# A change to a kernel

A Trainium2 kernel in raw Bass. Each change is traced through the code before it is run; then its result is given, and at the end why.

## The inputs

From the reference program:

~~~python
D_MODEL = 1024
BATCH = 1
SEQ = 1024
DEPTH = 1
DEC_BATCH = 8
DEC_SEQ = 8
PAST_LEN = 1024
PAGE_SIZE = 128
HEAD_DIM = 64
NSA_HEADS = 8
NSA_KV_HEADS = 2
NSA_GROUP = NSA_HEADS // NSA_KV_HEADS
CMP_BLOCK = 32
CMP_STRIDE = 16
CMP_HIDDEN = 2 * HEAD_DIM
SEL_BLOCK = 64
N_SELECT = 16
WINDOW = 512
FOX_HEADS = 8
N_BUCKETS = 32
MAX_DISTANCE = 128
D_FF = 2816
CONV_W = 3
PLE_DIM = 256
Q_BLOCK = 128
ALPHA = (2.0 * DEPTH) ** 0.25
BETA = (8.0 * DEPTH) ** -0.25
LN_EPS = 1e-5
NSA_Q_W = NSA_HEADS * HEAD_DIM
NSA_KV_W = NSA_KV_HEADS * HEAD_DIM
NSA_GATE_W = NSA_HEADS * 3
FOX_W = FOX_HEADS * HEAD_DIM
IN_SPLITS = (NSA_Q_W, 6 * NSA_KV_W, NSA_GATE_W, FOX_W, FOX_W, FOX_W, FOX_HEADS, D_MODEL, D_MODEL)
D_IN = sum(IN_SPLITS)
kernel_name = "hybrid_nsa_fox_decoder_step"
~~~

The reference program's inputs, by name, type and shape:

~~~text
x_prompt: float32 [1, 1024, 1024]
x_sample: float32 [8, 8, 1024]
p_prompt: float32 [1, 1, 1024, 256]
p_sample: float32 [1, 8, 8, 256]
cache_fox_kv: float32 [1, 80, 128, 2, 8, 64]
cache_fox_logf: float32 [1, 80, 128, 8]
cache_nsa_kv: float32 [1, 80, 128, 4, 2, 64]
state_nsa_win: float32 [1, 8, 512, 2, 2, 64]
state_ffn_conv: float32 [1, 8, 2, 2816]
page_table: int32 [8, 8]
w_in: float32 [1, 1024, 4896]
b_forget: float32 [1, 8]
nsa_cmp_pe: float32 [1, 2, 32, 64]
nsa_cmp_w1: float32 [1, 2, 32, 64, 128]
nsa_cmp_w2: float32 [1, 2, 128, 64]
rel_bias: float32 [32, 8]
w_branch_a: float32 [1, 512, 1024]
w_branch_b: float32 [1, 512, 1024]
w_out: float32 [1, 1024, 1024]
ln1_g: float32 [1, 1024]
ln1_b: float32 [1, 1024]
ln2_g: float32 [1, 1024]
ln2_b: float32 [1, 1024]
w_ffn_up: float32 [1, 1024, 2816]
w_ffn_gate: float32 [1, 1024, 2816]
ffn_conv_w: float32 [1, 3, 2816]
ffn_conv_b: float32 [1, 2816]
w_ffn_down: float32 [1, 2816, 1024]
w_ple: float32 [1, 256, 1024]
w_ple_gate: float32 [1, 1024, 1024]
~~~

## The kernel

This version passes the check below. Parts that the changes do not touch are left out, as marked.

~~~python
from contextlib import ExitStack
import concourse.bass as bass
from concourse import mybir
F32 = mybir.dt.float32
I32 = mybir.dt.int32
ALU = mybir.AluOpType
ACT = mybir.ActivationFunctionType
P = 128
D = 1024
KD = D // P
T = 1024
NREQ, TQ = 8, 8
# ... lines 13 to 17 left out
RP = NT * P
NTP = T // P
# ... lines 20 to 23 left out
WINDOW = 512
# ... lines 25 to 32 left out
FLOOR = 1.0e29
# ... lines 34 to 42 left out
CMP, SLC, WIN, FOX = 0, 1, 2, 3
# ... lines 44 to 68 left out
class EarlyLayout:
    def __init__(self, arena):
# ... lines 71 to 84 left out
        self.bias_slc = view(arena, 0, 2, 2, T)
        self.bias_fox, self.diag_fox, self.causal = view(arena, 4224, 2, 2, T), view(arena, 8320, 2, 4, P), view(arena, 9344, P)
        self.probs, self.probs_cmp = view(arena, 9472, 3, 2, T), view(arena, 15616, 2, 2, 64)
        self.fkT, self.fv = view(arena, 15872, 4, T), view(arena, 19968, NTP, FW)
        self.kcT, self.vc = view(arena, 24064, 64), view(arena, 24128, P, rows=64)
        self.nmax, self.sums = view(arena, 24256, 4, 2, 2), view(arena, 24272, 4, 2)
        self.bias_win = view(arena, 25088, 2, 2, WINDOW + P)
        self.keyT, self.v_slc, self.v_win = view(arena, 27648, 2, T), view(arena, 29696, NTP, P), view(arena, 30720, NTP, P)
def query_place(keep, kind, g):
    place = keep.qfT if kind == FOX else keep.qT
    return place[:, g, 0:KD * P].rearrange("p (k n) -> p k n", k=KD)
def query_weights(eng, keep, io, g):
    w_in = io["w_in"][0].rearrange("(k p) f -> p k f", p=P)
    for kvh in range(NKVH):
        c = C_NQ + kvh * NG * HD + g * HD
        eng.dma_start(query_place(keep, SLC, g)[:, :, kvh * HD:(kvh + 1) * HD], w_in[:, :, c:c + HD]).then_inc(keep.wn_in[g], 16)
    eng.dma_start(query_place(keep, FOX, g), w_in[:, :, C_FQ + g * P:C_FQ + (g + 1) * P]).then_inc(keep.wf_in[g], 16)
def slc_bias(eng, at, io, turn, there):
    for j in range(2):
        for half in range(2):
            eng.dma_start(at.bias_slc[:, half, j, :], bias_tile(io, half * NG + 2 * turn + j, False, P - T, P, T)).then_inc(there[j], 16)
# ... lines 106 to 113 left out
def project_rows(k, keep, io):
# ... lines 115 to 174 left out
    def rows_tensor(pe):
# ... lines 176 to 186 left out
        def two_pieces(i, low, high):
            t0, m = tiles[i]
            for c in range(KD):
                for n, q in ((low, 0), (high, HD)):
# ... lines 191 to 270 left out
def bias_tile(io, h, masked, first, rows, width):
    row = io["bias_rows"][h if isinstance(h, int) else bass.ds(h, 1)]
    return bass.AP(row.tensor, row.offset + (NDIST if masked else 0) + DIST0 + first, [[2 * NDIST - 1, rows], [1, width]])
def load_compressor(eng, io, cw, there):
    for kv in range(2):
        eng.dma_start(cw.w1[:, kv], io["nsa_cmp_w1"][0, kv].rearrange("(l two) d k -> (two d) l k", two=2)).then_inc(there, 16)
        eng.dma_start(cw.w2[:, kv], io["nsa_cmp_w2"][0, kv]).then_inc(there, 16)
        eng.dma_start(cw.pe[:, kv], io["nsa_cmp_pe"][0, kv].rearrange("(l two) d -> (two d) l", two=2), allow_slow_non_contiguous=True).then_inc(there, 16)
# ... lines 279 to 296 left out
def prepare_prompt(k, keep, io, rows):
# ... lines 298 to 300 left out
    with ExitStack() as local:
# ... lines 302 to 322 left out
        def _(sp):
# ... lines 324 to 333 left out
            src = io["o_nsa_kv"][0:T, 0:256].rearrange("(r q two) (c d) -> r two q c d", q=P, two=2, d=HD)
# ... lines 335 to 343 left out
            for b in range(NREQ):
                sp.dma_start(past[b * 8:(b + 1) * 8, PAST:PAST + TQ],
                             bass.AP(io["o_logf"].tensor, (T + b * TQ) * 8, [[1, 8], [8, TQ]]), allow_slow_non_contiguous=True).then_inc(new_in, 16)
# ... lines 347 to 364 left out
        def _(pe):
            rows_tensor(pe)
            def queries(g, first, kind, there, ready, saved):
                pe.wait_ge(there, 32 if kind == SLC else 16)
                if g:
                    pe.wait_ge(saved, g)
                for b, (t0, n) in enumerate(BLOCKS):
                    for c in range(KD):
                        mm = pe.matmul(ps[:, first + b, 0:n], query_place(keep, kind, g)[:, c, :], keep.xT[:, c, t0:t0 + n],
                                       start=(c == 0), stop=(c == KD - 1))
                mm.then_inc(ready, 1)
            def nsa(g):
                queries(g, 4, SLC, keep.wn_in[g], nsa_ready, nsa_saved)
            def fox(g):
                queries(g, 1, FOX, keep.wf_in[g], fox_ready, fox_saved)
# ... lines 380 to 414 left out
        def _(act):
            rows_scalar(act)
            def save(g):
                act.wait_ge(nsa_ready, g + 1)
                nc.scalar.activation(keep.qT[:, g, 0:726].rearrange("p (b n) -> p b n", b=2), ps[:, 4:6, 0:363], ACT.Copy, scale=SCALE)
                nc.scalar.activation(keep.qT[:, g, 726:R], ps[:, 6, 0:R - 726], ACT.Copy, scale=SCALE).then_inc(nsa_saved, 1)
# ... lines 421 to 423 left out
            nc.scalar.activation(ln[:], e[:], ACT.Ln, bias=1.0).then_inc(act_done, 1)
# ... lines 425 to 430 left out
            save(0)
# ... lines 432 to 438 left out
            save(1)
            save(2)
            act.wait_ge(hid_ready, 1)
            act.wait_ge(pb_saved, 1)
            for kv in range(2):
                nc.scalar.activation(cw.hid[:, kv].rearrange("p h n -> p (h n)"),
                                     ps[:, HIGH, kv * 2 * CMP_N:(kv + 1) * 2 * CMP_N], ACT.Gelu_apprx_tanh,
                                     bias=keep.cmp_bias[:, kv:kv + 1]).then_inc(hid_saved, 1)
            save(3)
        @block.vector
        def _(dve):
# ... lines 450 to 455 left out
            def save(g):
                dve.wait_ge(fox_ready, g + 1)
                nc.vector.tensor_scalar(keep.qfT[:, g, 0:726].rearrange("p (b n) -> p b n", b=2), ps[:, 1:3, 0:363], SCALE, None, ALU.mult)
                nc.vector.tensor_scalar(keep.qfT[:, g, 726:R], ps[:, 3, 0:R - 726], SCALE, None, ALU.mult).then_inc(fox_saved, 1)
# ... lines 460 to 475 left out
            nc.vector.tensor_tensor(z[:], keep.ff[:], bf[:].rearrange("p (o h) -> p o h", o=1).broadcast_to([P, NT, 8]),
                                    ALU.add).then_inc(z_done, 1)
# ... lines 478 to 482 left out
            step(nc.vector.tensor_scalar(w[:], e[:], 1.0, None, ALU.add))
# ... lines 484 to 489 left out
            save(0)
            dve.wait_ge(logfT_done, 2)
            dve.wait_ge(table_set, 2)
            nc.vector.tensor_tensor_scan(neg_c[:], one[0:8].broadcast_to([8, T]), logfT[:, 0:T], 0.0, ALU.mult,
                                         ALU.subtract).then_inc(sums_done, 1)
            dve.wait_ge(cw_in, 16 * COMPRESSOR_DMAS)
            for l in range(16):
                for kv in range(2):
# ... lines 498 to 500 left out
                    elif (l, kv) != (15, 1):
                        step(nc.vector.scalar_tensor_tensor(out=acc, in0=row, scalar=weight, in1=acc, op0=ALU.mult, op1=ALU.add))
                    else:
                        nc.vector.scalar_tensor_tensor(out=acc, in0=row, scalar=weight, in1=acc, op0=ALU.mult,
                                                       op1=ALU.add).then_inc(pe_weighted, 1)
# ... lines 506 to 508 left out
            save(1)
# ... lines 510 to 513 left out
            save(2)
# ... lines 515 to 523 left out
            nc.vector.tensor_copy(keep.vc[0:CMP_N, :], ps[0:CMP_N, HIGH, HD:HD + P]).then_inc(kcvc_saved, 1)
class Pair:
    def __init__(self, n, turn, i, branch, j):
        self.n, self.turn, self.i, self.branch, self.j = n, turn, i, branch, j
        self.g = 2 * turn + j
        done = self.done = turn * NTP + TILE_ORDER.index(i)
        self.group = 4 * done + GROUPS.index(branch)
        if branch == CMP:
            self.k0, self.width = 0, 8 * i + 7
            self.slot, self.buf, self.freed = j, done % 2, self.group - 8 + 1
        else:
            big = BIG.index(branch)
            self.k0, self.width = 0, (i + 1) * P
            if branch == WIN:
                self.k0 = max(0, i - WINDOW // P) * P
                self.width = (i + 1) * P - self.k0
            self.slot = (6 * done + 2 * big + j) % 3
            self.buf = (3 * done + big) % 2
            before = GROUPS.index(BIG[big - 2]) + 4 * (done - (big < 2))
            self.freed = before + 1
        self.tiles = [(self.k0 // P + t, s, w) for t, (s, w) in enumerate(split(self.width, P))]
        self.wide = self.width > 512
        self.chunks = split(len(self.tiles), 4)
TILE_ORDER = (6, 0, 5, 1, 4, 2, 3, 7)
FIRST_TILE, LAST_TILE = TILE_ORDER[0], TILE_ORDER[-1]
ORDER = ((CMP, 0), (SLC, 0), (SLC, 1), (WIN, 0), (CMP, 1), (WIN, 1), (FOX, 0), (FOX, 1))
# ... lines 550 to 556 stand in the diff
def turn_bank(p, c, half):
    return TURN_BANKS[(2 * (TURNED_BEFORE[p.n] + c) + half) % 3]
def pair_no(turn, i, branch, j):
    return (turn * NTP + TILE_ORDER.index(i)) * 8 + ORDER.index((branch, j))
def prompt_attention(k, keep, io):
    nc, ps, bank = k.nc, k.ps, k.bank
    with ExitStack() as local:
        at = keep.early
        bias_slc, bias_win, bias_fox, diag_fox, causal = at.bias_slc, at.bias_win, at.bias_fox, at.diag_fox, at.causal
        probs, probs_cmp, nmax, sums = at.probs, at.probs_cmp, at.nmax, at.sums
        spare = keep.xT[:].rearrange("p c n -> p (c n)")
        probsT = spare[:, 0:8 * T].rearrange("p (b t h j q) -> p b t h j q", b=2, t=NTP, h=2, j=2)
        probsT_cmp = spare[:, 8 * T:9 * T].rearrange("p (b t h j q) -> p b t h j q", b=2, t=1, h=2, j=2)
        (mask_in, win_in, fox_in, scores_ready, half_max, logits_done, exp_done, guarded, inverse_ready,
         diag_ready, normed, turned_a, turned_b, saved_a, saved_b, pv_done, nsa_saved, fox_saved) = k.sems(
            "mask_in", "win_bias_in", "fox_bias_in", "scores_ready", "half_max", "logits_done",
            "exp_done", "sum_guarded", "inverse_ready", "diag_ready", "normed", "pa_turned_a", "pa_turned_b",
            "pa_saved_a", "pa_saved_b", "pv_done", "pa_nsa_saved", "pa_fox_saved")
        slc_in = keep.slc_in
        queries_ready, queries_a, queries_b = k.sems("fox3_ready", "fox3_saved_a", "fox3_saved_b")
        query_banks = TURN_BANKS
        keep.cw_in, = k.sems("cw_in_r")
        keep.k_in = k.sems(*(f"k_pages{s}_in" for s in range(4)))
        ahead = RequestLayout(keep, keep.arena)
        win_copied, zero_set = k.sems("win_copied", "zero_set")
        (keep.raw_in, keep.neg_c_in, keep.const_in, keep.filled_in, keep.queries_ready, keep.neg_c_ready) = k.sems(
            "raw_in_r", "neg_c_in", "const_in_r", "filled_in", "queries_ready", "neg_c_ready")
        def scores_at(p, half, s=0, w=None):
            base = half * 1024 + (0 if p.wide else (p.n % 2) * 512)
            return bank[:, base + s:base + s + (p.width if w is None else w)]
        def probs_of(p, half, s=0, w=None):
            return (probs_cmp if p.branch == CMP else probs)[:, p.slot, half, s:s + (p.width if w is None else w)]
        def turned_of(p):
            return (probsT_cmp if p.branch == CMP else probsT)[:, p.buf]
        block = local.enter_context(nc.Block())
        @block.sync
        def _(sp):
            sp.dma_start(causal[:], io["c_causal"]).then_inc(mask_in, 16)
            for turn in range(2):
                if turn:
                    sp.wait_ge(logits_done, 2 * pair_no(0, LAST_TILE, CMP, 1) + 2)
                    slc_bias(sp, at, io, turn, slc_in)
                if turn:
                    sp.wait_ge(logits_done, 2 * pair_no(0, LAST_TILE, WIN, 1) + 2)
                for half in range(2):
                    for j in range(2):
                        sp.dma_start(bias_win[:, half, j, :],
                                     bias_tile(io, half * NG + 2 * turn + j, True, -WINDOW, P, WINDOW + P)).then_inc(win_in, 16)
                if turn:
                    sp.wait_ge(logits_done, 2 * pair_no(0, LAST_TILE, FOX, 1) + 2)
                for half in range(2):
                    for j in range(2):
                        row = io["neg_sums"][4 * turn + 2 * j + half:4 * turn + 2 * j + half + 1, :]
                        sp.dma_start(bias_fox[:, half, j, :], bass.AP(row.tensor, row.offset, [[0, P], [1, T]])).then_inc(fox_in, 16)
                if turn == 0:
                    sp.dma_start(io["o_win_sample"][:, 0:WINDOW - TQ, :],
                                 io["state_nsa_win"][0].rearrange("b t k h d -> b t (k h d)")[:, TQ:WINDOW, :]).then_inc(win_copied, 16)
                    sp.dma_start(io["o_win_sample"][:, WINDOW - TQ:WINDOW, :],
                                 io["o_win_rows"][T:R, :].rearrange("(b t) c -> b t c", t=TQ)).then_inc(win_copied, 16)
# ... lines 616 to 635 left out
            sp.wait_ge(logits_done, 2 * pair_no(1, LAST_TILE, CMP, 1) + 2)
            compressor_weights(sp, ahead, io, keep.cw_in)
            sp.wait_ge(logits_done, 2 * pair_no(1, LAST_TILE, WIN, 1) + 2)
            for p in range(4):
                key_pages(sp, ahead, io, keep.first_ids, 0, p, keep.k_in)
            sp.wait_ge(logits_done, 2 * NPAIR)
# ... lines 642 to 644 left out
        def _(pe):
            def scores(p):
                wait_for = p.n if p.wide or (p.n and PAIRS[p.n - 1].wide) else p.n - 1
                if wait_for > 0:
                    pe.wait_ge(logits_done, 2 * wait_for)
                pieces = split(p.width)
                for s, w in pieces:
                    cols = slice(p.k0 + s, p.k0 + s + w)
                    for half in range(2):
                        rows = slice(half * HD, (half + 1) * HD)
                        q = (keep.qfT if p.branch == FOX else keep.qT)[rows, p.g, p.i * P:(p.i + 1) * P]
                        if p.branch == FOX:
                            keys = keep.fkT[rows, p.g, cols]
                        elif p.branch == CMP:
                            keys = keep.kcT[rows, cols]
                        else:
                            keys = keep.keyT[rows, 0 if p.branch == SLC else 1, cols]
                        mm = pe.matmul(scores_at(p, half, s, w), q, keys, start=True, stop=True)
                        if s + w == p.width:
                            mm.then_inc(scores_ready, 1)
            def turn(p, c):
                t0, m = p.chunks[c]
                for half, turned, saved in ((0, turned_a, saved_b), (1, turned_b, saved_a)):
                    if c == 0:
                        pe.wait_ge(normed, 2 * p.n + half + 1)
                    if TURNED_BEFORE[p.n] + c + half >= 2:
                        pe.wait_ge(saved, TURNED_BEFORE[p.n] + c + half - 1)
                    for x, (kt, s, w) in enumerate(p.tiles[t0:t0 + m]):
                        mm = pe.transpose(ps[0:w, turn_bank(p, c, half), x * P:(x + 1) * P], probs_of(p, half, s, w), keep.ident[:])
                    mm.then_inc(turned, 1)
            def weighted_values(p, part):
                last = len(p.tiles) - 1
                cut = (last + 2) // 2
                some = list(enumerate(p.tiles))[part * cut:(part + 1) * cut]
                if p.branch != FOX and not some:
# ... lines 680 to 683 left out
                done = p.done
                if p.branch == FOX:
                    if part == 0:
                        pe.wait_ge(nsa_saved, done + 1)
                    for j in (part,):
                        for x, (kt, s, w) in enumerate(p.tiles):
                            for half in range(2):
                                h = 2 * (2 * p.turn + j) + half
# ... lines 692 to 694 left out
                else:
                    if p.branch == SLC and part == 0 and done:
                        pe.wait_ge(fox_saved, done)
                    for x, (kt, s, w) in some:
                        for half in range(2):
                            v = keep.vc[0:w, :] if p.branch == CMP else (keep.v_slc if p.branch == SLC else keep.v_win)[:, kt, :]
                            mm = pe.matmul(ps[half * HD:(half + 1) * HD, 6, 0:256], v[:, half * HD:(half + 1) * HD],
                                           turned[0:w, x, half].rearrange("p j q -> p (j q)"),
                                           start=(p.branch == SLC and x == 0), stop=(p.branch == WIN and x == last))
                if part == 1 if p.branch == FOX else some[-1][0] == last:
                    mm.then_inc(pv_done, 1)
            def values_beside(n):
                for part in (1, 0):
                    q = n - 1 - part
                    if 0 <= q < NPAIR and PAIRS[q].j == 1:
                        weighted_values(PAIRS[q], part)
            def last_queries(b):
                t0, n = BLOCKS[b]
                for c in range(KD):
                    mm = pe.matmul(ps[:, query_banks[b], 0:n], query_place(keep, FOX, NG - 1)[:, c, :], keep.xT[:, c, t0:t0 + n],
                                   start=(c == 0), stop=(c == KD - 1))
                mm.then_inc(queries_ready, 1)
            pe.wait_ge(keep.wf_in[NG - 1], 16)
            scores(PAIRS[0])
            scores(PAIRS[1])
            last_queries(0)
            scores(PAIRS[2])
            last_queries(1)
# ... lines 723 to 772 stand in the diff
                nc.vector.tensor_scalar(s, s, TINY, None, ALU.max).then_inc(guarded, 1)
                dve.wait_ge(guarded, p.n + 1)
                nc.vector.reciprocal(s, s).then_inc(inverse_ready, 1)
            def save(p, c):
                t0, m = p.chunks[c]
                w = p.tiles[t0][2]
                dve.wait_ge(turned_b, TURNED_BEFORE[p.n] + c + 1)
                if c == 0 and p.j == 0 and p.freed > 0:
                    dve.wait_ge(pv_done, p.freed)
                nc.vector.tensor_copy(turned_of(p)[0:w, t0:t0 + m, 1, p.j, :],
                                      ps[0:w, turn_bank(p, c, 1), 0:m * P].rearrange("p (t q) -> p t q", t=m)).then_inc(saved_b, 1)
            def save_queries(b):
# ... lines 785 to 804 stand in the diff
                act.wait_ge(logits_done, 2 * p.n + half + 1)
                x = probs_of(p, half)
                nc.scalar.activation(x, x, ACT.Exp, bias=nmax[:, p.n % 4, half, 0:1], scale=-1.0,
                                     accum_out=sums[:, p.n % 4, half:half + 1]).then_inc(exp_done, 1)
            def save(p, c):
                t0, m = p.chunks[c]
                w = p.tiles[t0][2]
                act.wait_ge(turned_a, TURNED_BEFORE[p.n] + c + 1)
                if c == 0 and p.j == 0 and p.freed > 0:
                    act.wait_ge(pv_done, p.freed)
                nc.scalar.copy(turned_of(p)[0:w, t0:t0 + m, 0, p.j, :],
                               ps[0:w, turn_bank(p, c, 0), 0:m * P].rearrange("p (t q) -> p t q", t=m)).then_inc(saved_a, 1)
            def save_out(p):
                heads, cols = slice(2 * p.turn, 2 * p.turn + 2), slice(p.i * P, (p.i + 1) * P)
                act.wait_ge(pv_done, p.group + 1)
                if p.branch == WIN:
# ... lines 821 to 843 stand in the diff
        def _(pool):
            def set_diagonal(p):
                if p.i == FIRST_TILE:
                    pool.wait_ge(fox_in, 64 * p.turn + 64)
                if p.done % NTP >= 2:
                    pool.wait_ge(logits_done, 2 * pair_no(p.turn, TILE_ORDER[p.done % NTP - 2], FOX, 1) + 2)
                nc.gpsimd.tensor_tensor(diag_fox[:, p.done % 2], bias_fox[:, :, :, p.i * P:(p.i + 1) * P].rearrange("p h j n -> p (h j) n"),
                                        causal[:].rearrange("p (o n) -> p o n", o=1).broadcast_to([P, 4, P]),
                                        ALU.add).then_inc(diag_ready, 1)
            nc.gpsimd.memset(ahead.q_nsa, 0.0).then_inc(zero_set, 1)
            nc.gpsimd.memset(ahead.same, 0.0).then_inc(zero_set, 1)
            nc.gpsimd.memset(ahead.fox_new, NEG).then_inc(zero_set, 1)
            pool.wait_ge(zero_set, 3)
            nsa_queries(nc, keep, ahead, 0, keep.queries_ready)
            pool.wait_ge(keep.queries_ready, 4)
            pool.wait_ge(mask_in, 16)
            for p in PAIRS:
                if p.branch == WIN and p.j == 0:
                    set_diagonal(p)
                pool.wait_ge(inverse_ready, p.n + 1)
                for half in range(2):
                    x = probs_of(p, half)
                    gate = 1.0 if p.branch == FOX else keep.gates[:, p.i, half * 12 + p.g * 3 + p.branch:half * 12 + p.g * 3 + p.branch + 1]
                    nc.gpsimd.tensor_scalar(x, x, sums[:, p.n % 4, half:half + 1], gate, ALU.mult, ALU.mult).then_inc(normed, 1)
            pool.wait_ge(keep.filled_in, 32)
            pool.wait_ge(keep.neg_c_in, 16)
            pool.wait_ge(normed, 2 * NPAIR)
            nc.gpsimd.tensor_tensor(ahead.neg_c[:, PAST:PAST + 64], ahead.neg_c[:, PAST:PAST + 64], ahead.fox_new[:, 56:120],
                                    ALU.add).then_inc(keep.neg_c_ready, 1)
# ... lines 873 to 883 left out
class Layout:
    def __init__(self, keep, arena):
# ... lines 886 to 911 left out
        self.sig, self.part = at(31232, 2, 2, 363), at(32684, 2, 363)
# ... lines 913 to 919 left out
        self.up = [old(1, 1026 * e, 2 + T) for e in range(2)]
# ... lines 921 to 974 left out
class Ring:
    BANKS = (0, 1, 2)
    def __init__(self):
# ... lines 978 to 980 left out
        self.done = [sum(1 for x in self.engine[:i + 1] if x == self.engine[i]) for i in range(len(self.order))]
    def bank(self, n, name):
        return self.BANKS[self.index[n, name] % 3]
class RequestLayout:
    def __init__(self, keep, arena):
        xT = keep.xT[:].rearrange("p c n -> p (c n)")
        def cut(flat):
            spot = [0]
            def at(*shape, to=None):
# ... lines 990 to 994 left out
                part = flat[:, spot[0]:spot[0] + n]
                spot[0] += n
                if len(shape) == 1:
                    return part
                names = " ".join("abcd"[:len(shape)])
                return part.rearrange(f"p ({names}) -> p {names}", **{"abcd"[j]: s for j, s in enumerate(shape[:-1])})
# ... lines 1001 to 1010 left out
        self.bias_slc, self.slc_new = at(PAST + TQ), at(P)
        self.bias_win, self.win_new = at(WINDOW + TQ), at(P)
        self.p_slc, self.p_win = at(PAST + 64), at(WINDOW + 64)
        self.pT_win, self.pT_cmp, self.pT_slc, self.o_nsa = at(5, P), at(P), at(9, P), at(P)
        self.importance, self.pick, self.block_mask = at(17), at(16), at(16)
        self.nmax, self.part, self.sums, self.coef = at(4), at(6), at(4), at(4)
# ... lines 1017 to 1029 left out
        self.winT, self.p_cmp = at(2, WINDOW), at(64)
        self.q_fox = at(2, 2, 320)
def compressor_weights(sp, at, io, there):
    for kv in range(2):
        sp.dma_start(at.w1[:, kv], io["nsa_cmp_w1"][0, kv].rearrange("(l two) d k -> (two d) l k", two=2)).then_inc(there, 16)
# ... lines 1035 to 1042 left out
def raw_page(sp, at, io, ids, n, r, p, there):
    sp.dma_start(at.raw[(p % 2) * 64:(p % 2) * 64 + 64, r, p // 2, :, :],
                 nsa_page(io, ids[n, r, p])[:, 0:384].rearrange("(q two) c -> q two c", two=2)).then_inc(there, 16)
def nsa_queries(nc, keep, at, n, there):
    for r in range(2):
        tok = slice(T + (2 * n + r) * TQ, T + (2 * n + r + 1) * TQ)
# ... lines 1049 to 1061 left out
def request_attention(k, keep, io, arena, x_back, m_there):
# ... lines 1063 to 1086 left out
    with nc.Block() as block:
        @block.sync
        def _(sp):
# ... lines 1090 to 1099 left out
            def values(n, p):
# ... lines 1101 to 1103 left out
                elif n or p >= 4:
# ... lines 1105 to 1150 left out
            for half in range(2):
                sp.wait_ge(fox_pv, 2 * N_ - 1 + half)
                part = slice(half * 4 * RP, (half + 1) * 4 * RP)
                sp.dma_start(flat[:, part], io["x_turned"][:, part]).then_inc(x_back[half], 16)
        @block.gpsimd
        def _(pool):
            def queries(n):
                for r in range(2):
                    tok = slice(T + (2 * n + r) * TQ, T + (2 * n + r + 1) * TQ)
# ... lines 1160 to 1173 left out
            for n in range(N_ + 1):
                if 0 < n < N_:
                    pool.wait_ge(neg_c_in, 16 * n + 16)
                    nc.gpsimd.tensor_tensor(at.neg_c[:, PAST:PAST + 64], at.neg_c[:, PAST:PAST + 64],
                                            at.fox_new[:, first_of(n):first_of(n) + 64], ALU.add).then_inc(neg_c_ready, 1)
                    pool.wait_ge(neg_c_ready, n + 1)
                if n == 0:
                    pool.wait_ge(fox_logits, 1)
                    for r in range(2):
                        for h in range(8):
                            rows = slice(r * 64 + h * 8, r * 64 + h * 8 + 8)
                            pool.dma_start(at.bias_slc[rows, :], bias_tile(io, h, 0, -PAST, TQ, PAST + TQ)).then_inc(bias_in, 16)
                            pool.dma_start(at.bias_win[rows, :], bias_tile(io, h, 1, -WINDOW, TQ, WINDOW + TQ)).then_inc(bias_in, 16)
                    pool.wait_ge(bias_in, 16 * BIASES)
                    for r in range(2):
                        half = slice(r * 64, (r + 1) * 64)
                        for dst, src, w in ((at.slc_new, at.bias_slc, PAST), (at.win_new, at.bias_win, WINDOW)):
                            nc.gpsimd.tensor_copy(dst[half, 56 + 8 * r:64 + 8 * r], src[half, w:w + TQ]).then_inc(set_ready, 1)
                    pool.wait_ge(set_ready, 7)
                else:
                    pool.wait_ge(picked, n)
                    nc.gpsimd.tensor_tensor(at.p_slc[:, 0:PAST].rearrange("p (j n) -> p j n", n=SEL),
                                            at.bias_slc[:, 0:PAST].rearrange("p (j n) -> p j n", n=SEL),
                                            at.block_mask.rearrange("p (j o) -> p j o", o=1).broadcast_to([P, 16, SEL]),
                                            ALU.add).then_inc(slc_biased, 1)
# ... lines 1199 to 1202 left out
        def _(pe):
            at_entry = [0]
            def enter(n, name):
# ... lines 1206 to 1208 left out
                if e >= 3:
                    pe.wait_ge(used[ring.engine[e - 3]], ring.done[e - 3])
                return ring.BANKS[e % 3]
            def consumed(n, name):
                e = ring.index[n, name]
                pe.wait_ge(used[ring.engine[e]], ring.done[e])
            def turn(b, col, rows, src):
                kk = src.shape[0]
                return pe.transpose(ps[0:rows, b, col:col + kk], src, keep.ident[0:kk, 0:kk])
            def keys(n, p):
                pe.wait_ge(k_in[p % 4], 32 * (2 * n + p // 4 + 1))
                for r in range(2):
                    b = enter(n, f"k{p}{'ab'[r]}")
                    for c in range(4):
                        mm = turn(b, c * P, P, at.pages[:, p % 4, r, c * P:(c + 1) * P])
# ... lines 1224 to 1245 left out
            def raw_turns(n, kv):
                if kv == 0:
                    pe.wait_ge(raw_in, 256 * (n + 1))
                for par in range(2):
                    for r in range(2):
                        b = enter(n, f"raw{kv}{par}{'ab'[r]}")
                        for pp in range(4):
                            mm = turn(b, pp * P, P, at.raw[:, r, pp, par, kv * P:(kv + 1) * P])
                        mm.then_inc(ring_filled, 1)
            def slc_turns(n):
                for x in range(2):
                    for r in range(2):
                        b = enter(n, f"slc{x}{'ab'[r]}")
                        for j in range(4):
                            mm = turn(b, j * P, P, at.raw[:, r, 2 * x + j // 2, j % 2, 256:384])
                        mm.then_inc(ring_filled, 1)
            def win_turns(n):
                pe.wait_ge(win_in, 32 * (n + 1))
                for r in range(2):
                    b = enter(n, f"win{'ab'[r]}")
                    for j in range(4):
                        mm = turn(b, j * P, P, at.win[:, r, j, 0:P])
                    mm.then_inc(ring_filled, 1)
            def prob_turns(n, name, probs, tiles):
                b = enter(n, name)
                for x, j in enumerate(tiles):
                    mm = turn(b, x * P, P, probs[:, j * P:(j + 1) * P])
                mm.then_inc(ring_filled, 1)
            def new_prob_turns(n, name, probs, w):
                b = enter(n, name)
                turn(b, 0, w, probs).then_inc(ring_filled, 1)
# ... lines 1277 to 1371 left out
            for n in range(N_ + 1):
# ... lines 1373 to 1417 left out
                if late:
                    pe.wait_ge(nsa_saved, n)
                    b = enter(m, "out_nsa")
                    turn(b, 0, P, at.o_nsa).then_inc(ring_filled, 1)
# ... lines 1422 to 1443 left out
        def _(act):
            def save(n, name, dst, src):
                e = ring.index[n, name]
                assert ring.engine[e] == 0
                act.wait_ge(ring_filled, e + 1)
                nc.scalar.copy(dst, src).then_inc(ring_act, 1)
            def exps(probs, w, j, done):
                nc.scalar.activation(probs[:, 0:w], probs[:, 0:w], ACT.Exp, bias=at.nmax[:, j:j + 1], scale=-1.0,
                                     accum_out=at.sums[:, j:j + 1]).then_inc(done, 1)
# ... lines 1453 to 1461 left out
            def gelu(n, kv):
                e = ring.index[n, f"hidden{kv}"]
                act.wait_ge(ring_filled, e + 1)
                nc.scalar.activation(at.hid[:, kv, :], ps[:, ring.bank(n, f"hidden{kv}"), 0:4 * CMP_N], ACT.Gelu_apprx_tanh,
                                     bias=keep.cmp_bias[:, kv:kv + 1]).then_inc(ring_act, 1)
            for n in range(N_ + 1):
                now, late, m = n < N_, n > 0, n - 1
                for p in range(NPAGE):
# ... lines 1470 to 1475 left out
                    if late and p == 1:
                        act.wait_ge(ring_dve, ring.done[ring.index[m, "win_scores"]])
# ... lines 1478 to 1505 left out
        def _(dve):
            def save(n, name, dst, src):
                e = ring.index[n, name]
                assert ring.engine[e] == 1
                dve.wait_ge(ring_filled, e + 1)
                nc.vector.tensor_copy(dst, src).then_inc(ring_dve, 1)
            def logits(dst, scores, bias, low, init, done):
                nc.vector.tensor_tensor_reduce(dst, scores, bias, -1.0, init, ALU.add, ALU.min, low).then_inc(done, 1)
# ... lines 1514 to 1544 left out
            for n in range(N_ + 1):
                now, late, m = n < N_, n > 0, n - 1
                for p in range(NPAGE):
# ... lines 1548 to 1586 left out
                    if now and p == 5:
                        dve.wait_ge(fox_scored, NPAGE * n + 4)
                        dve.wait_ge(ring_dve, ring.done[ring.index[n, "fox_new"]])
# ... lines 1590 to 1601 left out
                if late:
# ... lines 1603 to 1611 left out
                    nc.vector.scalar_tensor_tensor(out=at.o_nsa, in0=ps[:, S0, P:2 * P], scalar=at.coef[:, 2:3], in1=at.o_nsa,
                                                   op0=ALU.mult, op1=ALU.add).then_inc(nsa_step, 1)
                    dve.wait_ge(nsa_step, 2 * n)
                    nc.vector.scalar_tensor_tensor(out=at.o_nsa, in0=ps[:, S0, 2 * P:3 * P], scalar=at.coef[:, 1:2], in1=at.o_nsa,
                                                   op0=ALU.mult, op1=ALU.add).then_inc(nsa_saved, 1)
# ... lines 1617 to 1626 left out
                if now:
# ... lines 1628 to 1652 left out
                    dve.wait_ge(ring_dve, ring.done[e])
# ... lines 1654 to 1657 left out
def trunk(k, keep, io, arena, x_back, m_there):
    nc, ps, bank = k.nc, k.ps, k.bank
    x = keep.xT
    with ExitStack() as local:
# ... lines 1662 to 1759 left out
        def _(pe):
            def turn(i, src):
                t0, m = TILES[i]
                pe.wait_ge(normed2, i + 1)
                for h in range(2):
                    if i > 6:
                        pe.wait_ge(saved2, 2 * (i - 1) + h + 1)
                    for j in range(4):
                        c = 4 * h + j
                        ins = pe.transpose(ps[:, 6 + h, j * P:j * P + m], src[0:m, c * P:(c + 1) * P], keep.ident[0:m, 0:m])
                    ins.then_inc(turned2, 1)
# ... lines 1771 to 1911 left out
        def _(act):
            def deviation(i, aggregated, std_done):
                t0, m = TILES[i]
                act.wait_ge(aggregated, i + 1)
                nc.scalar.activation(rstd[0:m, i % 2:i % 2 + 1], moments[0:m, i % 2, 1:2], ACT.Sqrt, bias=eps[0:m, :]).then_inc(std_done, 1)
            def scale(i, gain, shift, turned, saved):
                t0, m = TILES[i]
                act.wait_ge(turned, 2 * i + 2)
                for c in range(KD):
                    ins = nc.scalar.activation(x[:, c, t0:t0 + m], x[:, c, t0:t0 + m], ACT.Identity,
                                               bias=shift[:, c:c + 1], scale=gain[:, c:c + 1])
                ins.then_inc(saved, 2)
            def save(i, gain, shift, turned, saved):
                t0, m = TILES[i]
                for h in range(2):
                    act.wait_ge(turned, 2 * i + h + 1)
                    for j in range(4):
                        c = 4 * h + j
                        ins = nc.scalar.activation(x[:, c, t0:t0 + m], ps[:, 6 + h, j * P:j * P + m], ACT.Identity,
                                                   bias=shift[:, c:c + 1], scale=gain[:, c:c + 1])
                    ins.then_inc(saved, 1)
# ... lines 1933 to 1947 left out
            def lift(c2, j):
# ... lines 1949 to 1955 left out
                else:
                    nc.scalar.copy(at.up[j // 3][:, 2 + t0:2 + T], src[:, 0:T - t0])
                    nc.scalar.copy(at.up_r[j // 3][:, :, 2:2 + TQ], src[:, T - t0:n].rearrange("p (b t) -> p b t", t=TQ)).then_inc(up_saved, 1)
# ... lines 1959 to 2002 left out
        def _(dve):
            def evacuate(i, slot, product, evacuated, folded):
                t0, m = TILES[i]
                for n in range(2):
# ... lines 2007 to 2012 left out
                    else:
                        ins.then_inc(folded, 1)
                        dve.wait_ge(folded, n + 1)
                        nc.vector.tensor_tensor(r, r, ps[HD:HD + m, b, :], ALU.add).then_inc(evacuated, 1)
# ... lines 2017 to 2032 left out
            with dve.Fori(0, KD // 2) as c2:
                for j in range(6):
# ... lines 2035 to 2041 left out
                    nc.vector.tensor_tensor(mergedT[:, bass.ds(2 * c2 + j // 3, 1), t0:t0 + n].rearrange("p o n -> p (o n)"),
                                            at.part[:, 0, 0:n], at.part[:, 1, 0:n], ALU.add).then_inc(merged, 1)
# ... lines 2044 to 2107 left out
            for q, (i, n) in enumerate(UNITS):
# ... lines 2109 to 2115 left out
                else:
# ... lines 2117 to 2124 left out
                    nc.vector.tensor_tensor(g, z[:, 0, :], ps[0:m, b, :], ALU.add).then_inc(gate_folded, 1)
                    nc.vector.tensor_tensor(z[:, 1, :], z[:, 1, :], ps[0:m, b + 1, :], ALU.add).then_inc(fold_step, 1)
# ... lines 2127 to 2131 left out
                nc.vector.tensor_tensor(r, r, g, ALU.add).then_inc(y_done, 1)
        @block.gpsimd
        def _(pool):
# ... lines 2135 to 2140 left out
            for dst, row in ((at.gain1, io["ln1_g"][0]), (at.shift1, io["ln1_b"][0])):
                pool.dma_start(dst, bass.AP(row.tensor, row.offset, [[0, P], [1, D]])).then_inc(ln_in, 16)
            for dst, row in ((g1, io["ln1_g"][0]), (s1, io["ln1_b"][0]), (g2, io["ln2_g"][0]), (s2, io["ln2_b"][0])):
                pool.dma_start(dst[:], row.rearrange("(k p) -> p k", p=P), allow_slow_non_contiguous=True).then_inc(ln_in, 16)
# ... lines 2145 to 2151 left out
            def tails(c2):
                for e in range(2):
# ... lines 2154 to 2156 left out
                    nc.gpsimd.tensor_copy(at.tail[e][:, 0:2], at.up[e][:, T:T + 2]).then_inc(tail_set, 1)
                    nc.gpsimd.tensor_copy(at.tail[e][:, 2:TAIL].rearrange("p (b r) -> p b r", r=2), at.up_r[e][:, :, TQ:TQ + 2]).then_inc(tail_set, 1)
            for i, (t0, m) in enumerate(TILES):
# ... lines 2160 to 2174 left out
                nc.gpsimd.tensor_tensor(f, f, at.shift1[0:m, :], ALU.add).then_inc(full_done, 1)
# ... lines 2176 to 2191 left out
            for dst, row in ((at.gain2, io["ln2_g"][0]), (at.shift2, io["ln2_b"][0])):
                pool.dma_start(dst, bass.AP(row.tensor, row.offset, [[0, P], [1, D]])).then_inc(gb2_in, 16)
            pool.wait_ge(gb2_in, 32)
            for i, (t0, m) in enumerate(TILES):
# ... lines 2196 to 2199 left out
                nc.gpsimd.tensor_tensor(r, r, at.shift2[0:m, :], ALU.add).then_inc(full_done2, 1)
# ... lines 2201 to 2296 left out
~~~

## The check

Each version is built for the chip and then run in the instruction-level simulator with its race detector on. The run must end, and the outputs must be finite and agree with the reference within bounds. A version can fail by a data race, a semaphore race, a deadlock, NaN or inf, wrong values, a read of memory that it has not written, or a refusal by the build. The simulator fills memory that was never written with NaN and refuses most reads of bytes that still belong to an earlier tile.

## Change 1, to the kernel above

~~~diff
--- before.py
+++ after.py
@@ -550,7 +550,8 @@
 GROUPS, BIG = (SLC, CMP, WIN, FOX), (SLC, WIN, FOX)
 PAIRS = [Pair((t * NTP + y) * 8 + x, t, i, br, j)
          for t in range(2) for y, i in enumerate(TILE_ORDER) for x, (br, j) in enumerate(ORDER)]
-NPAIR, AHEAD, VALUES_BEHIND = len(PAIRS), 3, 2
+NPAIR, AHEAD = len(PAIRS), 4
+TWOS = [(PAIRS[n], PAIRS[n + 1]) for n in range(0, NPAIR, 2)]
 TURNED_BEFORE = [sum(len(q.chunks) for q in PAIRS[:n]) for n in range(NPAIR + 1)]
 FOX_SPLITS = [sum(q.branch == FOX and q.i > 0 for q in PAIRS[:n]) for n in range(NPAIR + 1)]
 TURN_BANKS = (4, 5, 7)
@@ -723,50 +724,54 @@
             last_queries(2)
             pe.wait_ge(queries_a, 1)
             pe.wait_ge(queries_b, 1)
-            for p in PAIRS:
-                if p.n == 1:
-                    pe.wait_ge(queries_a, 2)
-                turn(p, 0)
-                if p.n + AHEAD < NPAIR:
-                    scores(PAIRS[p.n + AHEAD])
-                values_beside(p.n)
-                if len(p.chunks) > 1:
-                    turn(p, 1)
+            scores(PAIRS[3])
+            for two in TWOS:
+                for p in two:
+                    if p.n == 1:
+                        pe.wait_ge(queries_a, 2)
+                    for c in range(len(p.chunks)):
+                        turn(p, c)
+                first, second = two
+                if first.n + AHEAD < NPAIR:
+                    scores(PAIRS[first.n + AHEAD])
+                values_beside(first.n)
+                values_beside(second.n)
+                if second.n + AHEAD < NPAIR:
+                    scores(PAIRS[second.n + AHEAD])
             values_beside(NPAIR)
             values_beside(NPAIR + 1)
         @block.vector
         def _(dve):
-            def logits(p):
-                if p.i == FIRST_TILE:
+            def logits(p, half):
+                if half == 0 and p.i == FIRST_TILE:
                     if p.branch in (SLC, CMP):
                         dve.wait_ge(slc_in[p.j], 32 * p.turn + 32)
                     elif p.j == 0:
                         dve.wait_ge(win_in if p.branch == WIN else fox_in, 64 * p.turn + 64)
-                if p.j == 0 and p.branch == FOX:
+                if half == 0 and p.j == 0 and p.branch == FOX:
                     dve.wait_ge(diag_ready, p.done + 1)
-                for half in range(2):
-                    dve.wait_ge(scores_ready, 2 * p.n + half + 1)
-                    dst = probs_of(p, half)
-                    low = nmax[:, p.n % 4, half, 0:1]
-                    if p.branch == FOX:
-                        first = p.width - P
-                        part = nmax[:, p.n % 4, half, 1:2]
-                        if first:
-                            nc.vector.tensor_tensor_reduce(dst[:, 0:first], scores_at(p, half, 0, first), bias_fox[:, half, p.j, 0:first],
-                                                           -1.0, FLOOR, ALU.add, ALU.min, part).then_inc(half_max, 1)
-                            dve.wait_ge(half_max, 2 * FOX_SPLITS[p.n] + half + 1)
-                        nc.vector.tensor_tensor_reduce(dst[:, first:], scores_at(p, half, first, P), diag_fox[:, p.done % 2, 2 * half + p.j, :],
-                                                       -1.0, part if first else FLOOR, ALU.add, ALU.min, low).then_inc(logits_done, 1)
-                        continue
-                    if p.branch == SLC:
-                        bias = bias_slc[:, half, p.j, T - p.width:T]
-                    elif p.branch == WIN:
-                        bias = bias_win[:, half, p.j, WINDOW + P - p.width:WINDOW + P]
-                    else:
-                        first = T - P + 31 - p.i * P
-                        bias = bias_slc[:, half, p.j, first:first + 16 * (p.width - 1) + 1:16]
-                    nc.vector.tensor_tensor_reduce(dst, scores_at(p, half), bias, -1.0, FLOOR, ALU.add, ALU.min,
-                                                   low).then_inc(logits_done, 1)
+                dve.wait_ge(scores_ready, 2 * p.n + half + 1)
+                dst = probs_of(p, half)
+                low = nmax[:, p.n % 4, half, 0:1]
+                if p.branch == FOX:
+                    first = p.width - P
+                    part = nmax[:, p.n % 4, half, 1:2]
+                    if first:
+                        nc.vector.tensor_tensor_reduce(dst[:, 0:first], scores_at(p, half, 0, first), bias_fox[:, half, p.j, 0:first],
+                                                       -1.0, FLOOR, ALU.add, ALU.min, part).then_inc(half_max, 1)
+                        dve.wait_ge(half_max, 2 * FOX_SPLITS[p.n] + half + 1)
+                    nc.vector.tensor_tensor_reduce(dst[:, first:], scores_at(p, half, first, P), diag_fox[:, p.done % 2, 2 * half + p.j, :],
+                                                   -1.0, part if first else FLOOR, ALU.add, ALU.min, low).then_inc(logits_done, 1)
+                    return
+                if p.branch == SLC:
+                    bias = bias_slc[:, half, p.j, T - p.width:T]
+                elif p.branch == WIN:
+                    bias = bias_win[:, half, p.j, WINDOW + P - p.width:WINDOW + P]
+                else:
+                    first = T - P + 31 - p.i * P
+                    bias = bias_slc[:, half, p.j, first:first + 16 * (p.width - 1) + 1:16]
+                nc.vector.tensor_tensor_reduce(dst, scores_at(p, half), bias, -1.0, FLOOR, ALU.add, ALU.min,
+                                               low).then_inc(logits_done, 1)
             def invert(p):
                 dve.wait_ge(exp_done, 2 * p.n + 2)
                 s = sums[:, p.n % 4, :]
@@ -785,20 +790,31 @@
                 t0, n = BLOCKS[b]
                 dve.wait_ge(queries_ready, 3)
                 nc.vector.tensor_scalar(keep.qfT[:, NG - 1, t0:t0 + n], ps[:, query_banks[b], 0:n], SCALE, None, ALU.mult).then_inc(queries_a, 1)
-            for p in PAIRS[0:AHEAD]:
-                logits(p)
+            for p in PAIRS[0:3]:
+                logits(p, 0)
+                logits(p, 1)
             invert(PAIRS[0])
             invert(PAIRS[1])
             save_queries(0)
             save_queries(2)
-            for p in PAIRS:
-                save(p, 0)
-                if p.n + AHEAD < NPAIR:
-                    logits(PAIRS[p.n + AHEAD])
-                if len(p.chunks) > 1:
-                    save(p, 1)
-                if p.n + AHEAD - 1 < NPAIR:
-                    invert(PAIRS[p.n + AHEAD - 1])
+            for first, second in TWOS:
+                more = first.n + 3 < NPAIR
+                if more:
+                    logits(PAIRS[first.n + 3], 0)
+                save(first, 0)
+                if more:
+                    logits(PAIRS[first.n + 3], 1)
+                if len(first.chunks) > 1:
+                    save(first, 1)
+                for c in range(len(second.chunks)):
+                    save(second, c)
+                if more:
+                    invert(PAIRS[first.n + 2])
+                if first.n + 4 < NPAIR:
+                    logits(PAIRS[first.n + 4], 0)
+                    logits(PAIRS[first.n + 4], 1)
+                if more:
+                    invert(PAIRS[first.n + 3])
         @block.scalar
         def _(act):
             def exps(p, half):
@@ -821,23 +837,28 @@
                     nc.scalar.copy(keep.qT[:, heads, cols], ps[:, 6, 0:256].rearrange("p (j q) -> p j q", j=2)).then_inc(nsa_saved, 1)
                 elif p.branch == FOX:
                     nc.scalar.copy(keep.qfT[:, heads, cols], ps[:, 6, 256:512].rearrange("p (j q) -> p j q", j=2)).then_inc(fox_saved, 1)
-            for p in PAIRS[0:AHEAD]:
+            for p in PAIRS[0:3]:
                 exps(p, 0)
-                if p.n < AHEAD - 1:
-                    exps(p, 1)
+                exps(p, 1)
             act.wait_ge(queries_ready, 3)
             t0, n = BLOCKS[1]
             nc.scalar.activation(keep.qfT[:, NG - 1, t0:t0 + n], ps[:, query_banks[1], 0:n], ACT.Copy, scale=SCALE).then_inc(queries_b, 1)
-            for p in PAIRS:
-                save(p, 0)
-                if p.n + AHEAD - 1 < NPAIR:
-                    exps(PAIRS[p.n + AHEAD - 1], 1)
-                if len(p.chunks) > 1:
-                    save(p, 1)
-                if p.n + AHEAD < NPAIR:
-                    exps(PAIRS[p.n + AHEAD], 0)
-                q = PAIRS[p.n - VALUES_BEHIND] if p.n >= VALUES_BEHIND else None
-                if q and q.j == 1 and q.branch in (WIN, FOX):
+            for first, second in TWOS:
+                more = first.n + 3 < NPAIR
+                save(first, 0)
+                if more:
+                    exps(PAIRS[first.n + 3], 0)
+                if len(first.chunks) > 1:
+                    save(first, 1)
+                if more:
+                    exps(PAIRS[first.n + 3], 1)
+                for c in range(len(second.chunks)):
+                    save(second, c)
+                if first.n + 4 < NPAIR:
+                    exps(PAIRS[first.n + 4], 0)
+                    exps(PAIRS[first.n + 4], 1)
+                q = PAIRS[first.n - 1] if first.n else None
+                if q and q.branch in (WIN, FOX):
                     save_out(q)
             save_out(PAIRS[-1])
         @block.gpsimd
~~~

### Trace

1. Hunks in order.
- Constants: `AHEAD` 3 becomes 4, `VALUES_BEHIND` goes, `TWOS` groups pairs (n, n+1) for even n.
- PE: `scores(PAIRS[3])` is added before the loop. Each trip turns all chunks of both pairs, then scores n+4, values, scores n+5. Touches score banks 0-3, `TURN_BANKS`, bank 6, `normed`, `saved_a/b`, `logits_done`.
- DVE `logits` is split per half, with the same body. Touches `probs`, `probs_cmp`, `nmax`.
- DVE loop: `logits(first.n+3, 0)` now stands before `save(first, 0)`; the inverts move. Touches `turned_b`, `exp_done`, `sums`.
- ACT loop: the prologue runs both halves of pairs 0-2; exps n+3 and n+4 are interleaved with the saves; `save_out` runs for `first.n - 1`.

2. Slots for the first tile (done=0, i=6). `slot = (6*done + 2*big + j) % 3`; `6*done` drops out, so the slots repeat on every tile.
- Pair 0: CMP0, `probs_cmp` slot 0, width 55.
- Pair 1: SLC0, slot 0, width 896, wide, 2 chunks.
- Pair 2: SLC1, slot 1.
- Pair 3: WIN0, slot 2, k0=256, width 640, wide.
- Pair 4: CMP1, `probs_cmp` slot 1.
- Pair 5: WIN1, slot (2+1)%3=0.
- Pair 6: FOX0, slot 4%3=1.
- Pair 7: FOX1, slot 5%3=2.
- Pair 8: CMP0, `probs_cmp` slot 0. Pair 9: SLC0, slot 0.

Reuse distances in `probs`: 1→5, 2→6, 3→7, 5→9, 6→10, 7→11, all four. The CMP slots are reused after eight.

3. What orders the overwrite of a slot? `logits` writes `probs_of(p, half)` and waits only on `scores_ready` (plus bias waits and, for FOX, `half_max` between its own two writes). The readers of the old contents are PE's transposes in `turn`. There are two possible guards: a `scores_ready` increment from a matmul behind those transposes, or DVE's earlier wait on `turned_b`. The Trainium skill, page "TensorE: Matmul & The Clock Gate", states that matmuls start and end in program order and that a transpose is a matmul, so either guard covers all earlier transposes.

4. `logits(first.n+3)` is odd pair n+3, overwriting pair n-1. Pair n-1 was `second` of the previous trip, and DVE ran `save(second, c)` for every chunk there, waiting `turned_b >= TURNED_BEFORE + c + 1`. Trip 2: logits(5) writes slot 0; save(1,1) in trip 0 waited `turned_b >= 3`. The reads of pair 1 are complete.
`logits(first.n+4)` overwrites pair n, and follows `save(first, ...)` of the same trip. Trip 2: logits(6) follows save(2,1). Both reuses are guarded by printed waits.

5. `nmax` and `sums` at `p.n % 4`. logits(m) writes `nmax` slot m%4, last read by exps(m-4). DVE's `invert(m-4)` waited `exp_done >= 2(m-4)+2` a trip or more earlier. exps(m) writes `sums` slot m%4, last read by Pool's normalisation of m-4. For m=5: exps waits logits(5), which follows save(1,·), turn(1), and `normed >= 4`. For m=6: logits(6) follows save(2,·) and `normed >= 6`. The chain of waits holds.

6. Score banks. `wait_for = p.n` if p or p-1 is wide, else `p.n - 1`. `scores` is issued in increasing order 0,1,2,3,4,5,…, and `logits` runs 0,1,2, then 3,4, then 5,6, so the counts still match. A narrow pair uses banks 0,2 or 1,3 by parity, so concurrent scores(p) and logits(p-1) touch different banks.

7. Deadlock test, prologue. PE's scores(3) waits `logits_done >= 6`, met by the DVE prologue. DVE's invert(0), invert(1) need `exp_done >= 4`; ACT does six exps first. save_queries waits `queries_ready >= 3`, issued before PE's waits on `queries_a`. No cycle.

8. Trip 0.
- PE turn(0,0) needs `normed` 1,2, which follow invert(0). DVE logits(3,0) needs scores(3), already issued, then save(0,0).
- turn(1,0): index 1; half 0 has no saved wait, half 1 waits `saved_a >= 1`, ACT's save(0,0).
- turn(1,1): half 0 waits `saved_b >= 1`; half 1 waits `saved_a >= 2`, ACT's save(1,0), which follows exps(3,0) and exps(3,1). These need logits(3,1), which follows only DVE save(0,0). All are met.
- scores(4) waits `logits_done >= 8`, met. DVE invert(2) needs `exp_done >= 6`, met; logits(4) needs scores(4); invert(3) needs 8, met.
- scores(5): pair 5 is wide and waits 10, from logits(4). Trip 0 ends.

9. The `freed` waits on `pv_done`. GROUPS gives SLC 0, CMP 1, WIN 2, FOX 3. values_beside(n) runs part 1 of n-2 and part 0 of n-1 for j=1 pairs. Trip n calls n and n+1, the same sequence as before: trip 2 runs (2, part 0); trip 4 runs (2,1) and (4,0), giving `pv_done` 2; trip 6 runs (5,0), (5,1), giving 3; trip 8 runs (7,0), (7,1), giving 4.
- FOX0, pair 6: `freed` = 0+4·done+1 = 1, incremented in trip 4, before trip 6.
- SLC0, pair 9: BIG[-2]=WIN, `freed` = 2+0+1 = 3, incremented in trip 6, before trip 8.
- WIN0, pair 11: BIG[-1]=FOX, `freed` = 3+0+1 = 4, incremented in trip 8, before trip 10.
- CMP0, pair 16: group 9, `freed` 2.

Every increment comes from an earlier trip, so the turns that need these saves are not blocked.

10. Values read `probsT` after the saves. (4,0) now runs in trip 4, and (2,0) in trip 2, after the turns of both pairs. The waits at the head of `weighted_values` are left out (lines 680-683). From printed lines: turn(5,1) half 1 waits `saved_a >= TURNED_BEFORE[5]+1`, which covers pair 4's ACT save; half 0 waits `saved_b >= TURNED_BEFORE[5]`, which covers DVE's. For i=0, pair 11 has one chunk: turn(11,0) half 0 waits `saved_b >= TURNED_BEFORE[11]-1`, not covering pair 10's DVE save. That case depends on the unseen lines and yields no finding.

11. Bank 6.
- ACT `save_out(5)` comes at the end of trip 6 and waits `pv_done >= 3`, from PE's trip 6 values; these precede scores(11) and follow scores(10). ACT's exps(10) need only scores(10). No cycle.
- PE (7,0) in trip 8 waits `nsa_saved >= 1`, from that save_out.
- `save_out(7)` ends trip 8. (10,0) in trip 10 waits `fox_saved >= 1`.
- q = first.n-1 is odd: SLC0, WIN0, WIN1 or FOX1. The `q.j == 1` test is gone, so at first.n=4, q is pair 3, WIN0, and `q.branch in (WIN, FOX)` is true.

12. Following that case. `save_out(3)` runs at the end of ACT's trip 4: `act.wait_ge(pv_done, p.group + 1)` with group 2, so 3. That third increment comes from (5,1) in PE's trip 6.
PE trip 6 begins with turn(6,0). Chunks so far: 1,2,2,2,1,2, so `TURNED_BEFORE[6]` = 10. Half 1 waits `saved_a >= 10`, met by ACT's trip 4 saves. turn(6,1), index 11, since FOX width 896 has two chunks: half 1 waits `saved_a >= 11`, which is ACT's save(6,0) in trip 6. That save stands behind the blocked `save_out(3)`. PE cannot reach (5,0) or (5,1), so `pv_done` stays at 2.

13. Weighing. ACT waits on `pv_done >= 3`, and PE waits on `saved_a >= 11`, which only ACT can give. The cycle forms on every schedule in the first tile. The surplus `nsa_saved` increment and the extra bank 6 read lie beyond the blocked wait and are never reached. Steps 4 to 9 found no earlier race in printed lines. The run is expected to deadlock.

Verdict before the run: it deadlocks (chance of passing: 3 in 100).

### Result

The version deadlocked.

~~~text
DeadlockException: Deadlock detected!
simulate(): machine quiescent with 36 timeline(s) still parked — deadlock:
  core 0 I-2719: parked on SemWait { wait: SyncWait { sync_type: semaphore, id: 185, ant_name: Some("logits_done"), wait_mode: sem_ge_imm, wait_value: Some(122), wait_reg: None }, receive_overhead_ns: 0 }
  core 0 I-3189: parked on SemWait { wait: SyncWait { sync_type: semaphore, id: 193, ant_name: Some("pa_saved_a"), wait_mode: sem_ge_imm, wait_value: Some(11), wait_reg: None }, receive_overhead_ns: 29 }
  core 0 I-5940: parked on SemWait { wait: SyncWait { sync_type: semaphore, id: 192, ant_name: Some("pa_turned_b"), wait_mode: sem_ge_imm, wait_value: Some(12), wait_reg: None }, receive_overhead_ns: 7 }
[cut]
~~~

## Trying a fix

Step 12 found this. `pa_saved_a` 11 is PE's turn(6,1), half 1; `pa_turned_b` 12 is DVE's save(6,1); `logits_done` 122 is SP downstream. The cut message omits ACT's wait. The repair must keep `save_out` to pairs with `j == 1`, whose group is finished.

~~~diff
--- before.py
+++ after.py
@@ -859,5 +859,5 @@
                     exps(PAIRS[first.n + 4], 1)
                 q = PAIRS[first.n - 1] if first.n else None
-                if q and q.branch in (WIN, FOX):
+                if q and q.j == 1 and q.branch in (WIN, FOX):
                     save_out(q)
             save_out(PAIRS[-1])
~~~

ACT then saves only pairs 5 and 7 of each tile, in trips 6 and 8, where PE issues the values that raise `pv_done` to 3 and 4 before it needs another ACT save. Each group is saved once, with FOX1 of the last tile after the loop. The later order of `probsT`, the score banks and `freed` shows no new cycle. The remaining risk is the left-out head of `weighted_values`, whose waits likely cover both engines' saves, and trips the deadlock hid. Chance of passing: 89 in 100.

The patched version passed the check.

The run confirms that the restored test removes the deadlock and that the waits in the left-out head of `weighted_values`, about which the forecast guessed, close no cycle; the patched version was not run on a chip. The patch cures the fault and gives up nothing: the pairwise turns and the score lead of four stay. The final `save_out(PAIRS[-1])` already takes a j=1 pair. No run tested the other hunks alone.

## Why change 1 failed

The rule comes from the code: no wait may need an increment that depends on a later instruction of its own queue. Before the change `q.j == 1` kept it: `save_out` took only the second pair of WIN and of FOX.

A chip would hang too (not run): the Trainium skill, "Debugging Trainium Hangs", names unsatisfiable semaphore waits as a cause.

The trace in hindsight. Steps 11 and 12 decided it.

Step 11's "exps(10) need only scores(10)" is false: they wait `logits_done` 21 and 22, and `logits(10)` also stands behind VectorE's saves of pairs 6 and 7 and `invert(8)`. The finding of no cycle there still holds.

Step 4's "`logits(first.n+4)` overwrites pair n" is false where that pair is CMP (4, 8, 12, …): it writes `probs_cmp`, whose slot was last used eight pairs earlier (pair 8 overwrites pair 0, and pair 4 is the first use of its slot). VectorE's saves of that earlier pair lie two trips back, so the reuse is still guarded.

Step 10 rested on left-out lines. The patched version keeps that order, so the simulator found no race there, which settles nothing about the chip. The surplus `nsa_saved` increment of step 13 is absent from the patched version.

To carry over. When a per-item loop is regrouped into pairs, list every item that reaches each conditional call, especially where a term of the condition was dropped. For each wait so reached, check that the increment meeting it does not depend on a later instruction of the same queue.
